# A change to a kernel

A Trainium2 kernel in raw Bass. Each change is traced through the code before it is run; then its result is given, and at the end why.

## The inputs

From the reference program:

~~~python
D_MODEL = 1024
BATCH = 1
SEQ = 2048
DEPTH = 1
DEC_BATCH = 1
DEC_SEQ = 64
PAST_LEN = 1024
CHUNK = 64
D_CONV = 1024
CONV_W = 31
N_HEADS = 16
N_KV_HEADS = 4
HEAD_DIM = 64
GROUP = N_HEADS // N_KV_HEADS
D_ATTN = N_HEADS * HEAD_DIM
IDX_HEADS = 8
IDX_DIM = 64
TOPK_MAX = 256
N_BUCKETS = 32
MAX_DIST = 128
Q_BLOCK = 128
EPS = 1e-6
SPLITS = (2 * D_CONV, D_CONV, D_ATTN, N_KV_HEADS * HEAD_DIM, N_KV_HEADS * HEAD_DIM, D_ATTN,
          IDX_HEADS * IDX_DIM, IDX_DIM, IDX_HEADS, 2 * D_MODEL)
D_IN = 2 * D_CONV + D_CONV + 2 * D_ATTN + 2 * N_KV_HEADS * HEAD_DIM + IDX_HEADS * IDX_DIM + IDX_DIM + IDX_HEADS + 2 * D_MODEL
kernel_name = 'hybrid_conformer_dsa_stream_step'
_drawn_inputs = setup_inputs
def setup_inputs(seed: int = 0) -> dict:
    key = jax.random.key(seed)
    ks = jax.random.split(key, 22)
    def n(k, shape, s):
        return jax.random.normal(k, shape, jnp.float32) * s
    return {
        'x_prompt': n(ks[0], (BATCH, SEQ, D_MODEL), 1.0),
        'x_sample': n(ks[1], (DEC_BATCH, DEC_SEQ, D_MODEL), 1.0),
        'c_prompt': n(ks[2], (BATCH, D_MODEL), 1.0),
        'c_sample': n(ks[3], (DEC_BATCH, D_MODEL), 1.0),
        'cache_k': n(ks[4], (DEPTH, DEC_BATCH, PAST_LEN, N_KV_HEADS, HEAD_DIM), 1.0),
        'cache_v': n(ks[5], (DEPTH, DEC_BATCH, PAST_LEN, N_KV_HEADS, HEAD_DIM), 1.0),
        'cache_kidx': n(ks[6], (DEPTH, DEC_BATCH, PAST_LEN, IDX_DIM), 1.0),
        'state_conv': n(ks[7], (DEPTH, DEC_BATCH, CONV_W - 1, D_CONV), 0.5),
        'rel_bias': n(ks[8], (N_BUCKETS, N_HEADS), 0.5),
        'ada_w': n(ks[9], (DEPTH, D_MODEL, 3 * D_MODEL), D_MODEL ** -0.5),
        'ada_b': n(ks[10], (DEPTH, 3 * D_MODEL), 0.02),
        'norm_pre': 1.0 + n(ks[11], (DEPTH, D_MODEL), 0.05),
        'norm_post': 1.0 + n(ks[12], (DEPTH, D_MODEL), 0.05),
        'w_in': n(ks[13], (DEPTH, D_MODEL, D_IN), D_MODEL ** -0.5),
        'conv_w': n(ks[14], (DEPTH, CONV_W, D_CONV), CONV_W ** -0.5),
        'conv_b': n(ks[15], (DEPTH, D_CONV), 0.02),
        'conv_ln_g': 1.0 + n(ks[16], (DEPTH, D_CONV), 0.05),
        'conv_ln_b': n(ks[17], (DEPTH, D_CONV), 0.02),
        'w_conv_out': n(ks[18], (DEPTH, D_CONV, D_MODEL), D_CONV ** -0.5),
        'w_attn_out': n(ks[19], (DEPTH, D_ATTN, D_MODEL), D_ATTN ** -0.5),
        'w_out': n(ks[20], (DEPTH, D_MODEL, D_MODEL), D_MODEL ** -0.5),
    }
def setup_inputs(seed=0):
    import zlib
    import numpy as np
    out = dict(_drawn_inputs(seed))
    spreads = {}
    factors = {'conv_b': 3.937, 'conv_ln_b': 5.993}
    for name, (base, spread) in spreads.items():
        noise = np.random.default_rng([zlib.crc32(name.encode()), seed]).standard_normal(out[name].shape)
        drawn = base * np.exp(spread * noise) if base else spread * noise
        out[name] = __import__('jax').numpy.asarray(drawn.astype(out[name].dtype))
    for name, factor in factors.items():
        out[name] = (out[name] * factor).astype(out[name].dtype)
    return out
~~~

## The kernel

This version passes the check below. Parts that the changes do not touch are left out, as marked.

~~~python
import math
from contextlib import ExitStack
import numpy as np
import concourse.bass as bass
from concourse import mybir
F32 = mybir.dt.float32
F32R = mybir.dt.float32r
BF16 = mybir.dt.bfloat16
F16 = mybir.dt.float16
I32 = mybir.dt.int32
ALU = mybir.AluOpType
ACT = mybir.ActivationFunctionType
AX = mybir.AxisListType
ds = bass.ds
P = 128
D = 1024
KC = D // P
SEQ, DEC, PAST = 2048, 64, 1024
T = SEQ + DEC
NT = SEQ // P
# ... lines 21 to 23 left out
HEADS, KV, HD = 16, 4, 64
GROUP = HEADS // KV
# ... lines 26 to 29 left out
KEYS = SEQ + PAST + DEC
SKEYS = PAST + DEC
# ... lines 32 to 39 left out
ROWW = 2 * KV * HD + HD + IH
UPAD = STATE + SEQ + STATE + DEC
YW = UPAD - STATE
NEAR = 2 * P
BROW = NEAR + P - 1
NEG = -1e30
LOWEST = -3.0e38
MASKPAD = 64
KPAD = KEYS + MASKPAD
W = T // 2
# ... lines 50 to 61 left out
    half = NB // 2
# ... lines 63 to 72 left out
class Memory:
    def __init__(self, nc, ctx):
        self.nc, self.ctx = nc, ctx
        sb = lambda n, s, d=F32: ctx.enter_context(nc.sbuf_tensor(n, s, d))
        self.ident = sb("ident", [P, P])
        self.mean_ones = sb("mean_ones", [P, P])
        self.fold = sb("fold", [P, HD])
        self.ones = sb("ones", [P, 1])
        self.vecs = sb("vecs", [P, KC, NROWS])
        self.mod = sb("mod", [P, 3, KC, 2])
        self.mod_a = sb("mod_a", [P, KC, 2])
        self.gate_g = sb("gate_g", [P, KC, 2])
        self.rstd = sb("rstd", [P, NT + 1])
        self.wi = sb("wi", [P, NT + 1, IH])
        self.psum = [ctx.enter_context(nc.psum_tensor(f"psum{i}", [P, 2048], F32)) for i in range(2)]
# ... lines 88 to 93 stand in the diff
        self.end = self.base + size - 64
    def bank(self, n):
        return self.psum[n // 4][:, (n % 4) * 512:(n % 4 + 1) * 512]
    def signals(self, ctx, prefix):
# ... lines 98 to 101 left out
        def sem(name):
            held.append(self.nc.alloc_semaphore(name=prefix + name))
            return held[-1]
        ctx.callback(clear)
        return sem
    def high(self, parts):
        return (self.end - sum((int(np.prod(shape[1:])) * mybir.dt.size(dt) + 63) // 64 * 64 for shape, dt in parts)) // 64 * 64
    def layout(self, name, parts, at=None):
        at, out = self.base if at is None else at, []
        self.at = {}
        for k, (shape, dt) in enumerate(parts):
            size = int(np.prod(shape[1:])) * mybir.dt.size(dt)
            self.at[f"{name}{k}"] = at
            out.append(self.nc.alloc_sbuf_tensor_at(f"{name}{k}", shape, dt, offset=at))
            at += (size + 63) // 64 * 64
        assert at <= self.end, (name, at - self.end)
        return out
def setup_stage(nc, mem, x, w, scr):
    with ExitStack() as ctx:
        sem = mem.signals(ctx, "setup_")
        NA, AB = 6, 3
        parts = mem.layout("su", [
# ... lines 124 to 129 left out
        kc, kic, kct, kict, onehot, relb, brow, silu_c, ss, newton, wraw, mrow = parts[4 + AB:]
        s_vec, s_cache, s_bias = sem("vec"), sem("cache"), sem("bias")
# ... lines 132 to 136 left out
        s_ct, s_cte, s_store, s_b, s_be = sem("ct"), sem("cte"), sem("store"), sem("b"), sem("be")
# ... lines 138 to 141 left out
        def _(sp):
# ... lines 143 to 166 left out
        def _(act):
# ... lines 168 to 187 left out
        def _(pool):
# ... lines 189 to 304 left out
def row_stage(nc, mem, x, w, out, scr, xall, whi, wlo):
    with ExitStack() as ctx:
        sem = lambda n: ctx.enter_context(nc.semaphore("row_" + n))
        parts = mem.layout("rw", [([P, NT + 1, D], F32), ([P, KC, ROWW], F32R), ([P, KC, ROWW], F32R)]
                           + [([P, KC, P], F32)] * 2 + [([P, KC, P], F32R)] * 4
                           + [([P, ROWW], F32)] * 2 + [([P, 3, P], F32)] * 2)
        h, stage, kt = parts[3:5], parts[9:11], parts[11:13]
        half_acts = [([P, KC, W], F32R)] * 2
        kept = mem.layout("ha", half_acts, at=mem.high(half_acts))
        assert mem.high(half_acts) >= mem.base + sum((int(np.prod(part.shape[1:])) * 4 + 63) // 64 * 64 for part in parts)
        KEEP = W // P
        early = mem.layout("eq", [([P, KC, P], F32R)] * 4 + [([P, KC, P], F32)] * 4)
# ... lines 317 to 332 left out
        HALF = ROWW // 2
        WI = KVW + HD
        NTL = NT + 1
        tr = mem.psum[0][:, 0:D]
        zs = [[mem.bank(2 + 2 * b + k)[:, 0:HALF] for k in range(2)] for b in range(2)]
# ... lines 338 to 344 left out
            def high(t):
                act.wait_ge(s_h, t + 1)
                if t == 0:
                    act.wait_ge(mem.s_bias, 16)
                    act.wait_ge(mem.s_cache, 48)
                if t >= KEEP + 2:
                    act.wait_ge(s_mm, t - 1)
                    act.wait_ge(s_hid[t % 2], 32 * ((t - KEEP) // 2))
                if t == KEEP + 2:
                    act.wait_ge(s_tail, 32)
                nc.scalar.copy(parts_of(t)[0], h[t % 2][:]).then_inc(s_hi, 1)
# ... lines 356 to 505 left out
    def __init__(self, sections):
        self.sections, self.first = sections, [0]
        for _, steps in sections:
            self.first.append(self.first[-1] + steps)
# ... lines 510 to 520 left out
    def __init__(self, nc, sem, raw, whi, wlo, psum, ones):
        self.ones = ones[:].unsqueeze(2).to_broadcast([P, KC, P])
        self.nc, self.raw, self.whi, self.wlo, self.psum = nc, raw, whi, wlo, psum
        self.s_raw = [sem("raw0"), sem("raw1")]
        self.s_hi, self.s_split, self.s_mm, self.s_read = sem("hi"), sem("split"), sem("mm"), sem("read")
    def load(self, engine, b, before, src):
        if is_later(before):
            engine.wait_ge(self.s_split, 2 * before + b - 1)
        engine.dma_start(self.raw[b][:], src).then_inc(self.s_raw[b], 16)
# ... lines 530 to 537 left out
    def product(self, pe, b, before, ahi, alo, ready=None):
# ... lines 539 to 550 left out
    def __init__(self, engine, sem, done=0):
        self.engine, self.sem, self.done = engine, sem, done
# ... lines 553 to 556 left out
class Search:
    SCALAR = (15, 12, 14, 11, NT, 4, 3)
    VECTOR = (13, 9, 7, 2, 6, 10, 8, 5)
    ROUNDS = 32
    def __init__(self):
        order = self.SCALAR + self.VECTOR
        self.column = {t: j for j, t in enumerate(order)}
        assert sorted(order) == list(range(2, NT + 1))
def part_of(scores, t):
    return scores[:, score_offset(t):score_offset(t) + keys_of(t)[1]]
def count_signs(nc, act, search, scores, r, junks, cells, s_cand, s_sign):
    act.wait_ge(s_cand, r + 1)
    done = len(search.SCALAR) * r
    for k, t in enumerate(search.SCALAR):
# ... lines 571 to 573 left out
        nc.scalar.activation(junks[(done + k) % 2][:, 0:keys_of(t)[1]], part_of(scores, t), ACT.Sign,
                             bias=cells["candidate"][:, j:j + 1].bitcast(F32), scale=-1.0, accum_out=cells["count"][:, j:j + 1]).then_inc(s_sign, 1)
def select_keys(nc, dve, search, s_chain, s_cand, s_sign, scores, masks, cells, junk, equal, rank):
# ... lines 577 to 587 left out
    def reach(tiles, threshold, compare=ALU.is_lt):
        done = chain.done
# ... lines 590 to 615 left out
    plain, low, next_low, high, carry = (limbs[:, k, :] for k in range(5))
# ... lines 617 to 651 left out
def gate_stage(nc, mem, w, scr, kept, early):
    total = score_offset(NT) + SKEYS
    search = Search()
    with ExitStack() as ctx:
        sem = mem.signals(ctx, "gate_")
        ntk = NT - 1
        parts = mem.layout("gt", [([P, total], F32)] + [([P, W], F32)] * 4 + [([P, KC, P], F32)] * 2 + [([P, KC, P], F32R)] * 4)
# ... lines 659 to 662 left out
        at = mem.at["gt10"] + 4 * KC * P
        ki, *rest = mem.layout("gs", [([P, KEYS], F32R)] + [([P, QB, P], F32R)] * 4, at=at)
        qhi, qlo = rest[0:2], rest[2:4]
        ki_raw = nc.alloc_sbuf_tensor_at("gs_raw", [P, KEYS], F32, offset=at + KIW)
        assert at + 2 * KIW <= mem.high([([P, KC, W], F32R)] * 2)
        late = mem.layout("gl", [([P, W], F32)] + [([P, SEQ], BF16)] * 3 + [([P, SEQ], F16)]
                          + [([P, ntk], F32)] * 3 + [([P, ntk], I32)] * 4 + [([P, 1], I32), ([P, 5, ntk], I32)], at=at)
        ustage, junk, equal, junk2, rank = late[0:5]
        cells = {"count": late[5], "goal": late[6], "short": late[7], "value": late[8],
# ... lines 672 to 677 stand in the diff
        qi_hi = [nc.alloc_sbuf_tensor_at(f"gq_hi{b}", [P, W], F32R, offset=mem.base + (4 * total + 63) // 64 * 64 + 4 * W * b) for b in range(2)]
        qi_lo = [nc.alloc_sbuf_tensor_at(f"gq_lo{b}", [P, W], F32R, offset=mem.base + (4 * total + 63) // 64 * 64 + 4 * W * (2 + b)) for b in range(2)]
        relu = stage[2:4]
        UW, YH = STATE + SEQ + STATE + DEC - W, SEQ + STATE + DEC - W
        (masks, *conv) = mem.layout("cv", [([P, total + MASKPAD], BF16)] + [([P, UW], F32)] * 4 + [([P, YH], F32)] * 4)
# ... lines 683 to 687 left out
        s_second, s_ki, s_kis, s_qhi = sem("second"), sem("ki"), sem("kis"), sem("qhi")
        s_early, s_wfirst = sem("early"), [sem("wfirst0"), sem("wfirst1")]
# ... lines 690 to 696 left out
        s_qst, s_q = [sem("qst0"), sem("qst1")], [sem("q0"), sem("q1")]
        s_dot, s_relu, s_acc = sem("dot"), sem("relu"), sem("acc")
        s_chunk, s_wst, s_wld = sem("chunk"), [sem("wst0"), sem("wst1")], [sem("wld0"), sem("wld1")]
        s_store = [sem("store0"), sem("store1")]
# ... lines 701 to 708 left out
        QI, FRONT, E = 8, 6, 2
        order = ([("gm", i) for i in range(FRONT // 2)] + [("u", i) for i in range(KC)] + [("gm", i) for i in range(FRONT // 2, KC)]
                 + [(kind, i) for kind in ("gc", "ga", "q") for i in range(KC // 2)])
        pairs = [(half, kind, i) for half in range(2) for kind, i in order]
        half_pairs = len(order)
        BLOCKS = 2 * half_pairs
        PAIR0 = (QI - E) // 2
# ... lines 716 to 721 stand in the diff
            width = keys_of(t)[1]
            n = -(-width // 1024)
            return [(k * (width // n), width // n) for k in range(n)]
        dots_after = [0]
        for t, g in units:
# ... lines 727 to 753 left out
        def _(sp):
            def load(n):
                b = n % 2
                if n >= E + 4:
                    sp.wait_ge(pr.s_split, n - E - 1)
                if n >= QI + 2:
                    keep(n - QI - 2)
                if n < QI + BLOCKS:
                    sp.dma_start(raw[b][:], weights(n)).then_inc(pr.s_raw[b], 16)
# ... lines 763 to 780 left out
            def queries(k):
                t, g = units[k]
                n = P if t < NT else DEC
                if k == 0:
                    sp.wait_ge(s_kis, 2)
                for b in range(2):
                    sp.wait_ge(s_qst[b], 64 if (t + 1) * P <= W else 128)
                if k >= 2:
                    sp.wait_ge(s_dot, dots_after[k - 1])
                for part, name in ((qhi, "qih"), (qlo, "qil")):
                    for half in range(2):
                        sp.dma_start(part[k % 2][half * HD:(half + 1) * HD, :, 0:n].bitcast(F32),
                                     scr[name].rearrange("(h d) t -> d h t", d=HD)[:, QB * g:QB * (g + 1), t * P:t * P + n]).then_inc(s_q[k % 2], 16)
# ... lines 794 to 812 left out
            def conv_load(k):
                half, c = k // 4, 2 * (k % 4)
                for c, e in ((c, 2 * (k % 2)), (c + 1, 2 * (k % 2) + 1)):
# ... lines 816 to 818 left out
                    else:
                        sp.dma_start(u[e][:, 0:STATE + SEQ - W], rows[:, W - STATE:SEQ]).then_inc(s_uload[k % 2], 16)
                        sp.dma_start(u[e][:, UW - DEC:UW], rows[:, SEQ:T]).then_inc(s_uload[k % 2], 16)
# ... lines 822 to 831 left out
            for k in range(8):
                if k + 1 == 4:
                    sp.wait_ge(s_ustore, 16 * 2 * KC)
                if k:
# ... lines 836 to 841 stand in the diff
        @block.gpsimd
        def _(pool):
            def store(m):
                half, _, i = pairs[m]
# ... lines 846 to 877 left out
        def _(pe):
# ... lines 879 to 909 left out
            for k, (t, g) in enumerate(units):
                key0, width = keys_of(t)
                pe.wait_ge(s_q[k % 2], 64 * (k // 2 + 1))
                for h in range(QB):
                    for o, w_ in pieces_of(t):
                        if count >= 2:
                            pe.wait_ge(s_relu, count - 1)
                        for at, m in widths(0, w_):
                            keys = ki[:, key0 + o + at:key0 + o + at + m]
# ... lines 919 to 1058 left out
        def _(dve):
# ... lines 1060 to 1099 left out
            for k in range(8):
# ... lines 1101 to 1114 left out
                for k_ in range(CONV_W):
                    for e, (c, mine, to) in enumerate(both):
# ... lines 1117 to 1122 left out
                            ins = nc.vector.scalar_tensor_tensor(to[:, 0:width], mine[:, k_:k_ + width], tap, to[:, 0:width], ALU.mult, ALU.add)
                        ins.then_inc(s_tap, 1)
                        if step in gated_at:
# ... lines 1126 to 1132 stand in the diff
    RING = 3
    TILES = [t for k in range(NT // 2) for t in (k, NT - 1 - k)] + [NT]
    def __init__(self):
        self.units = [(g, t) for g in range(KV) for t in self.TILES]
        self.blocks = [-(-keys_of(t)[1] // P) for _, t in self.units]
        self.first, self.pairs = [], []
# ... lines 1139 to 1164 left out
        self.end = len(self.pairs) + self.LAG + 4
        self.steps = range(self.begin, self.end)
        self.chunks_at = {s: [x[1:] for x in placed if x[0] == s] for s in self.steps}
        done = [max(x[0] for x in placed if x[1] == u) for u in range(len(self.units))]
        at = lambda when: {s: [u for u, w in enumerate(when) if w == s] for s in self.steps}
# ... lines 1170 to 1189 left out
    def queries(self, u):
        return P if self.units[u][1] < NT else DEC
    def near(self, u):
# ... lines 1193 to 1197 left out
    def chunks(self, u):
        width = keys_of(self.units[u][1])[1]
        last = self.near(u)[0]
        rest = width - last
        n = -(-rest // 512)
        size = 320 if self.units[u][1] == NT else 512
        out = [(k, min(size, rest - k)) for k in range(0, rest, size)]
        assert len(out) == n
# ... lines 1206 to 1212 stand in the diff
    NTL = NT + 1
    VB = (SEQ + PAST) // P + 1
    GW = GROUP * HD
    VW = HD + 1
# ... lines 1217 to 1249 stand in the diff
        s_q, s_ga, s_st = [sem("q0"), sem("q1")], [sem(f"ga{i}") for i in range(3)], [sem("st0"), sem("st1")]
# ... lines 1251 to 1261 stand in the diff
        def buffer_free(engine, u):
            if u >= 3:
                engine.wait_ge(s_S, plan.last[u - 3] + 1)
        @block.sync
        def _(sp):
            def group(g):
                cols = slice(g * HD, (g + 1) * HD)
                if g >= 1:
                    sp.wait_ge(s_ktmp, 4 * g)
                    sp.wait_ge(s_kst, g)
                if g >= 2:
                    end = NTL * (g - 1) - 1
# ... lines 1274 to 1290 stand in the diff
                if g:
                    heads = slice(g * GROUP, (g + 1) * GROUP)
                    sp.dma_start(bias[g % 2][:], scr["bias"][heads, P - 1:P - 1 + P * (BROW - 1)]
                                 .rearrange("h (q r) -> q h r", r=BROW - 1)[:, :, 0:NEAR]).then_inc(s_brow, 16)
                    bias_columns(g)
            def bias_columns(g):
                heads = slice(g * GROUP, (g + 1) * GROUP)
                for d in range(2):
                    at = NEAR - 1 - P * d
                    sp.dma_start(btl[g % 2][:, d, :].rearrange("p (h q) -> p h q", h=GROUP).bitcast(F32),
                                 scr["biasT"][heads, at:at + P * (BROW - 1)]
                                 .rearrange("h (k r) -> k h r", r=BROW - 1)[:, :, 0:P]).then_inc(s_b, 16)
            def queries(u):
                g, t = units[u]
                n = plan.queries(u)
                if u >= 2:
                    sp.wait_ge(s_query, 2 * (u - 1))
                for half in range(2):
                    sp.dma_start(qraw[u % 2][half * HD:(half + 1) * HD, 0:GROUP * n].rearrange("d (h t) -> d h t", h=GROUP),
                                 scr["q"][g * GW:(g + 1) * GW, t * P:t * P + n].rearrange("(h d) t -> d h t", d=HD)).then_inc(s_q[u % 2], 16)
            def gates(u):
# ... lines 1312 to 1315 left out
                sp.dma_start(ga[u % 3][:, :, 0:n],
                             scr["ga"][g * GW:(g + 1) * GW, t * P:t * P + n].rearrange("(c p) t -> p c t", p=P)).then_inc(s_ga[u % 3], 16)
            def store(u):
                g, t = units[u]
                n = plan.queries(u)
                sp.wait_ge(s_gate, u + 1)
                sp.dma_start(scr["a"][g * GW:(g + 1) * GW, t * P:t * P + n].rearrange("(c p) t -> p c t", p=P),
                             astage[u % 2][:, :, 0:n]).then_inc(s_st[u % 2], 16)
            for s in plan.steps:
# ... lines 1325 to 1331 stand in the diff
                for u in plan.gates_at[s]:
                    gates(u)
            for b in range(2):
# ... lines 1335 to 1384 stand in the diff
                nc.gpsimd.tensor_tensor(q2[u % 3][0:HD, :], qraw[u % 2][0:HD, :], qhi[u % 3][0:HD, :].bitcast(F32), ALU.subtract).then_inc(s_query, 1)
            def nears(u, piece=None):
                g, t = units[u]
                width, n, c0 = plan.near(u)
# ... lines 1389 to 1398 stand in the diff
                        pool.wait_ge(s_ring, plan.slot[("max",) + before + (len(plan.chunks(before[0])) - 1,)] + 1)
                    if width > n and h < 2:
                        nc.gpsimd.tensor_copy(near[e % 2][:, 0:width - n], masks[:, o:o + width - n])
                    nc.gpsimd.tensor_tensor(near[e % 2][:, width - n:width], bias[g % 2][:, h, c0:c0 + n],
# ... lines 1403 to 1415 stand in the diff
                u, mine = pairs[j]
                g, t = units[u]
                b = mine[k]
                n = GROUP * plan.queries(u)
                key0, width = keys_of(t)
                o = score_offset(t)
                keys = slice(key0 + b * P, key0 + (b + 1) * P)
                dst = st[j % 2][:, k, 0:n]
                if k == 0 and j >= 2:
# ... lines 1425 to 1430 stand in the diff
                nc.tensor.matmul(dst, k2[g % 2][0:VW, keys], q2[u % 3][0:VW, 0:n], start=False, stop=False)
                d = b - (plan.blocks[u] - 2)
                if d >= 0:
                    if u % NTL == 0:
                        pe.wait_ge(s_bias, 2 * g + 2)
# ... lines 1436 to 1442 left out
            def values(j, k):
# ... lines 1444 to 1448 left out
                if k == 0:
                    pe.wait_ge(s_plo, j + 1)
                    if b == 0:
                        if u >= 1:
                            pe.wait_ge(s_acc, u)
                        if u % NTL == 0:
                            pe.wait_ge(s_vst, 3 * g + 3)
                end = b == plan.blocks[u] - 1
# ... lines 1457 to 1502 left out
                    last = nc.tensor.transpose(bank(("cols", u))[:, c * n:(c + 1) * n], orow[u % 2][0:n, c * P:(c + 1) * P], mem.ident[0:n, 0:n])
                last.then_inc(s_rp, 1)
            pe.wait_ge(s_set, POOL_SET + DVE_SET)
# ... lines 1506 to 1522 left out
                for u in plan.cols_at[s]:
                    columns(u)
# ... lines 1525 to 1538 stand in the diff
                if j is not None:
                    u, mine = pairs[j]
                    n = GROUP * plan.queries(u)
# ... lines 1542 to 1546 left out
                    nc.scalar.activation(phi[j % 3][:, 0:len(mine), 0:n], src, ACT.Exp).then_inc(s_phi, 1)
                for u in plan.shift_at[s]:
# ... lines 1549 to 1552 left out
                    nc.scalar.copy(q2[u % 3][HD:VW, 0:n], bank(("shift", u))[HD:VW, 0:n]).then_inc(s_aux, 1)
                for u in plan.copy_at[s]:
# ... lines 1555 to 1558 left out
                    nc.scalar.copy(accs[u % 2][:, 0:n], acc[0:VW, 0:n]).then_inc(s_acc, 1)
        @block.vector
        def _(dve):
            nc.vector.memset(masks[:, total:total + MASKPAD], NEG).then_inc(s_set, 1)
            nc.vector.tensor_copy(ident_r[:], mem.ident[:]).then_inc(s_set, 1)
# ... lines 1564 to 1582 stand in the diff
                k, w = plan.chunks(u)[c]
                o = score_offset(t) + k
                r = plan.slot[("max", u, h, c)]
                e = GROUP * u + h
                if c == len(plan.chunks(u)) - 1:
                    dve.wait_ge(s_near, e + 1)
# ... lines 1589 to 1596 left out
                nc.vector.tensor_tensor_reduce(out=junk[r % 2][:, 0:w], in0=bank(("max", u, h, c))[:, 0:w], in1=other, scale=1.0, scalar=LOWEST,
                                               op0=ALU.add, op1=ALU.max, accum_out=mx[:, u % 2, h, c:c + 1]).then_inc(s_ring, 1)
            def negate(u):
                n = len(plan.chunks(u))
                dve.wait_ge(s_ring, plan.slot[("max", u, GROUP - 1, n - 1)] + 1)
                if u >= 2:
                    dve.wait_ge(s_zp, u - 1)
                nc.vector.tensor_reduce(zs[u % 2][:, :, HD], mx[:, u % 2, :, 0:n], axis=AX.X, op=ALU.max, negate=True).then_inc(s_neg, 1)
# ... lines 1605 to 1623 left out
                nc.vector.tensor_tensor(astage[u % 2][:, :, 0:n], bank(("cols", u))[:, 0:2 * n].rearrange("p (c q) -> p c q", c=2),
                                        ga[u % 3][:, :, 0:n], ALU.mult).then_inc(s_gate, 1)
# ... lines 1626 to 1643 left out
def branch_stage(nc, mem, x, w, out, scr):
# ... lines 1645 to 1648 left out
    BLOCKS = [(r, k, k % 2) for r in range(len(runs)) for k in range(KC)]
    HALVES = 2 * KC
    with ExitStack() as ctx:
        sem = lambda n: ctx.enter_context(nc.semaphore("br_" + n))
        parts = mem.layout("br", [([P, KC, W], F32R)] * 4 + [([P, KC, P], F32)] * 2 + [([P, KC, P], F32R)] * 4
# ... lines 1654 to 1669 left out
        s_first = [sem(f"first{c}") for c in range(KC)]
        s_fhi, s_flo = sem("fhi"), sem("flo")
        s_second, s_acts, s_merged = sem("second"), sem("acts"), sem("merged")
        s_gate, s_old, s_store = [sem("gate0"), sem("gate1")], [sem("old0"), sem("old1")], [sem("store0"), sem("store1")]
# ... lines 1674 to 1754 left out
            def high(q):
                half, at = q // NCH, cols(q)
                act.wait_ge(s_out, q + 1)
                nc.scalar.copy(acts[half][0][:, :, at], y[half][:, :, at]).then_inc(s_nhi, 1)
# ... lines 1759 to 1966 left out
def output_stage(nc, mem, x, out, scr, ready):
    with ExitStack() as ctx:
        sem = lambda n: ctx.enter_context(nc.semaphore("out_" + n))
        whi, wlo, gain, mhi0, mlo0, xt0 = ready
        parts = mem.layout("ou", [([P, KC, P], F32R)] * 2 + [([P, D], F32)] * 3 + [([P, 2], F32)] * 4, at=mem.base + 2 * KC * W * 4)
# ... lines 1972 to 1975 left out
        s_m, s_x, s_store = [sem("m0"), sem("m1")], [sem("x0"), sem("x1")], [sem("store0"), sem("store1")]
# ... lines 1977 to 1997 left out
        def _(sp):
            sp.wait_ge(mem.s_last, 32)
            def load(t, b, before):
                n = DEC if sample(t) else P
                if is_later(before):
                    sp.wait_ge(s_mm, t - 1)
                if b or is_later(before):
                    sp.dma_start(mlo[b][:, :, 0:n].bitcast(F32),
                                 scr["m2"].rearrange("(c p) t -> p c t", p=P)[:, :, ds(t * P, n)]).then_inc(s_m[b], 16)
                if is_later(before):
                    sp.wait_ge(s_y, t - 1)
                src = x["x_sample"][0] if sample(t) else x["x_prompt"][0, ds(t * P, P), :]
                if b or is_later(before):
                    sp.dma_start(xt[b][0:n, :], src).then_inc(s_x[b], 16)
            tiles(sp, load)
        @block.scalar
        def _(act):
            nc.scalar.preload_act_table(ACT.Sqrt)
            def high(t, b, before):
                act.wait_ge(s_m[b], 16 * (before + b))
                nc.scalar.copy(mhi[b][:], mlo[b][:].bitcast(F32)).then_inc(s_hi, 1)
# ... lines 2019 to 2027 left out
        def _(dve):
            def low(t, b, before):
# ... lines 2030 to 2057 left out
        def _(pe):
# ... lines 2059 to 2071 left out
        def _(pool):
            def store(t, b, before):
                pool.wait_ge(s_y, t + 1)
                dst, n = (out["y_sample"], DEC) if sample(t) else (out["y_prompt"][ds(t * P, P), :], P)
                pool.dma_start(dst, yt[b][0:n, :]).then_inc(s_store[b], 16)
            tiles(pool, store)
            pool.wait_ge(s_store[0], 16 * (NT // 2 + 1))
            pool.wait_ge(s_store[1], 16 * (NT // 2))
def build(nc, x, w, out, scr, upto=99, probe=None):
    with ExitStack() as ctx:
        mem = Memory(nc, ctx)
        xall, whi, wlo = setup_stage(nc, mem, x, w, scr)
# ... lines 2084 to 2094 stand in the diff
            output_stage(nc, mem, x, out, scr, ready)
SCRATCH = {"k": (KV * HD, KEYS), "ki": (HD, KEYS), "bias": (HEADS, P * BROW), "biasT": (HEADS, P * BROW + NEAR), "hhi": (P, KC, T), "hlo": (P, KC, T),
           "qih": (IH * HD, T), "qil": (IH * HD, T), "q": (D, T), "u": (D, T), "y": (D, YW), "gm": (2 * D, T), "gc": (D, T), "ga": (D, T),
           "a": (D, T), "m": (D, T), "m2": (D, T), "ws": (56, 2, P, KC * P), "rows": (HEADS, 2 * BROW)}
# ... lines 2099 to 2115 left out
    for name, shape, _ in OUTPUTS:
# ... lines 2117 to 2122 left out
~~~

## The check

Each version is built for the chip and then run in the instruction-level simulator with its race detector on. The run must end, and the outputs must be finite and agree with the reference within bounds. A version can fail by a data race, a semaphore race, a deadlock, NaN or inf, wrong values, a read of memory that it has not written, or a refusal by the build. The simulator fills memory that was never written with NaN and refuses most reads of bytes that still belong to an earlier tile.

## Change 1, to the kernel above

~~~diff
--- before.py
+++ after.py
@@ -88,6 +88,10 @@
         self.s_bias = nc.alloc_semaphore(name="bias_rows")
         self.s_cache = nc.alloc_semaphore(name="cache_rows")
         self.s_last = nc.alloc_semaphore(name="last_merged")
+        self.s_front = nc.alloc_semaphore(name="front_keys")
+        self.s_keys = nc.alloc_semaphore(name="first_keys")
+        self.s_near = nc.alloc_semaphore(name="first_bias")
+        self.s_first = [nc.alloc_semaphore(name=f"first_queries{u}") for u in range(2)]
         self.base = (nc.sbuf_base + 63) // 64 * 64
         size = nc.sbuf_usable_end - self.base - 64
         ctx.enter_context(nc.sbuf_tensor("arena", [P, size // 4 - 16], F32))
@@ -672,6 +676,9 @@
                  "candidate": late[9], "taken": late[10], "flip": late[11], "bit": late[12], "limbs": late[13]}
         assert mem.at["gl13"] + 20 * ntk <= mem.high([([P, KC, W], F32R)] * 2)
         junks = (junk2, rank)
+        ustage_end = mem.at["gl1"]
+        first = FirstGroup(nc, mem)
+        assert first.at >= ustage_end
         ahi, alo = kept
         early_hi, early_lo, early_raw = early
         second = mem.layout("gb", [([P, KC, W], F32R)] * 2)
@@ -716,6 +723,7 @@
         u_done = [sum(1 for p in pairs[:m] if p[1] == "u") for m in range(len(pairs) + 1)]
         o_done = [m - u_done[m] for m in range(len(pairs) + 1)]
         TAPS = 2 * (CONV_W + 1)
+        FETCH_AT = 6
         tiles = list(range(2, NT + 1))
         units = [(t, g) for t in tiles for g in range(IH // QB)]
         def pieces_of(t):
@@ -836,6 +844,11 @@
                     conv_store(k - 1)
                 if k + 1 < 8:
                     conv_load(k + 1)
+                if k == FETCH_AT:
+                    for b in range(2):
+                        sp.wait_ge(s_store[b], 16 * o_done[half_pairs])
+                    sp.wait_ge(mem.s_bias, 48)
+                    first.load(sp, scr)
             conv_store(7)
             for b in range(2):
                 sp.wait_ge(s_ystore[b], 16 * KC)
@@ -1126,7 +1139,30 @@
                             gated(gated_at[step])
                         step += 1
                 dve.wait_ge(s_tap, base + TAPS)
-    return masks
+    return masks, first
+class FirstGroup:
+    FRONT = KPAD // 2
+    def __init__(self, nc, mem):
+        self.nc, self.mem = nc, mem
+        end = mem.high([([P, KC, W], F32R)] * 2)
+        after = (end + 4 * (KPAD - KEYS) - 4 * KPAD) // 64 * 64
+        self.at = after - 4 * GROUP * P * 2 - 4 * GROUP * NEAR
+        self.end = after + 4 * KPAD
+        assert after + 4 * KEYS <= end
+        *self.qraw, self.bias, self.keys = mem.layout("fg", [([P, GROUP * P], F32)] * 2 + [([P, GROUP, NEAR], F32), ([P, KPAD], F32R)], at=self.at)
+    def load(self, sp, scr):
+        mem, cut, qraw, bias, keys = self.mem, self.FRONT, self.qraw, self.bias, self.keys
+        for half in range(2):
+            sp.dma_start(keys[half * HD:(half + 1) * HD, 0:cut].bitcast(F32), scr["k"][0:HD, 0:cut]).then_inc(mem.s_front, 16)
+        for u in range(2):
+            t = AttentionPlan.TILES[u]
+            for half in range(2):
+                sp.dma_start(qraw[u][half * HD:(half + 1) * HD, :].rearrange("d (h t) -> d h t", h=GROUP),
+                             scr["q"][0:GROUP * HD, t * P:(t + 1) * P].rearrange("(h d) t -> d h t", d=HD)).then_inc(mem.s_first[u], 16)
+        sp.dma_start(bias[:], scr["bias"][0:GROUP, P - 1:P - 1 + P * (BROW - 1)]
+                     .rearrange("h (q r) -> q h r", r=BROW - 1)[:, :, 0:NEAR]).then_inc(mem.s_near, 16)
+        for half in range(2):
+            sp.dma_start(keys[half * HD:(half + 1) * HD, cut:KEYS].bitcast(F32), scr["k"][0:HD, cut:KEYS]).then_inc(mem.s_keys, 16)
 class AttentionPlan:
     LAG = 2
     MOST = 4
@@ -1206,7 +1242,7 @@
         return out + [(rest, last)]
     def pair(self, s):
         return s if 0 <= s < len(self.pairs) else None
-def attention_stage(nc, mem, x, out, scr, masks):
+def attention_stage(nc, mem, x, out, scr, masks, first):
     total = score_offset(NT) + SKEYS
     plan = AttentionPlan()
     units, pairs = plan.units, plan.pairs
@@ -1217,33 +1253,25 @@
     Q4 = GROUP * P
     with ExitStack() as ctx:
         sem = lambda n: ctx.enter_context(nc.semaphore("att_" + n))
-        parts = mem.layout("at", [([P, total + MASKPAD], BF16)]
-                           + [([P, KPAD], F32R)] * 4
-                           + [([P, VB, 2, VW], F32R)] * 2
-                           + [([P, VB, HD], F32)]
-                           + [([P, GROUP, NEAR], F32)] * 2
-                           + [([P, 2, Q4], F32R)] * 4
-                           + [([P, Q4], F32)] * 2
-                           + [([P, Q4], F32R)] * 6
-                           + [([P, 2, 512], F32)] * 3
-                           + [([P, 2, 512], F32R)] * 3
-                           + [([P, 512], F32)] * 2 + [([P, 512], BF16)] * 2
-                           + [([VW, Q4], F32)] * 2 + [([P, GW], F32)] * 2
-                           + [([P, 2, P], F32)] * 5
-                           + [([P, GROUP, VW], F32R)] * 2
-                           + [([P, Q4], BF16), ([P, P], F32R)]
-                           + [([P, 2, GROUP, 4], F32), ([P, 2, GROUP], F32)])
-        masks_, kst, k2, vst, vraw = parts[0], parts[1:3], parts[3:5], parts[5:7], parts[7]
-        bias, bth, btl = parts[8:10], parts[10:12], parts[12:14]
-        qraw, qhi, q2 = parts[14:16], parts[16:19], parts[19:22]
-        prob, phi = parts[22:25], parts[25:28]
-        near, junk = parts[28:30], parts[30:32]
-        accs, orow = parts[32:34], parts[34:36]
-        ga, astage = parts[36:39], parts[39:41]
-        zs, ident4, ident_r = parts[41:43], parts[43], parts[44]
-        mx, rinv = parts[45:47]
-        plo = [nc.alloc_sbuf_tensor_at(f"at_plo{i}", [P, 2, 512], F32R, offset=mem.at[f"at{22 + i}"]) for i in range(3)]
-        ktmp = nc.alloc_sbuf_tensor_at("at_ktmp", [P, KPAD // 2], F32R, offset=mem.at["at7"])
+        before = mem.layout("at", [([P, total + MASKPAD], BF16)] + [([P, KPAD], F32R)] * 3 + [([P, VB, 2, VW], F32R)] * 2
+                            + [([P, VB, HD], F32), ([P, GROUP, NEAR], F32), ([P, 2, Q4], F32R)]
+                            + [([P, GW], F32)] * 2 + [([P, GROUP, VW], F32R)] + [([P, 2, GROUP, 4], F32), ([P, 2, GROUP], F32)])
+        ktmp = nc.alloc_sbuf_tensor_at("at_ktmp", [P, KPAD // 2], F32R, offset=mem.at["at6"])
+        assert mem.at["at13"] + 8 * GROUP <= first.at
+        (_, kst1, *k2), vst, vraw, bias1, bth0, orow, zs0, (mx, rinv) = (before[0:4], before[4:6], before[6], before[7], before[8], before[9:11],
+                                                                    before[11], before[12:14])
+        qraw, bias0, kst0 = first.qraw, first.bias, first.keys
+        rest = mem.layout("az", [([P, 2, 512], F32)] * 3 + [([P, 2, 512], F32R)] * 3
+                          + [([P, 2, Q4], F32R)] * 3 + [([P, Q4], F32R)] * 6
+                          + [([P, 512], F32)] * 2 + [([P, 512], BF16)] * 2 + [([VW, Q4], F32)] * 2
+                          + [([P, 2, P], F32)] * 5 + [([P, GROUP, VW], F32R), ([P, Q4], BF16), ([P, P], F32R)],
+                          at=(first.end + 63) // 64 * 64)
+        prob, phi, (bth1, *btl) = rest[0:3], rest[3:6], rest[6:9]
+        qhi, q2, near, junk, accs = rest[9:12], rest[12:15], rest[15:17], rest[17:19], rest[19:21]
+        ga, astage, zs1, ident4, ident_r = rest[21:24], rest[24:26], rest[26], rest[27], rest[28]
+        kst, bias, bth, zs = [kst0, kst1], [bias0, bias1], [bth0, bth1], [zs0, zs1]
+        plo = [nc.alloc_sbuf_tensor_at(f"at_plo{i}", [P, 2, 512], F32R, offset=mem.at[f"az{i}"]) for i in range(3)]
+        ktmp0 = nc.alloc_sbuf_tensor_at("at_ktmp0", [P, KPAD], F32R, offset=mem.at["az0"])
         st = [mem.psum[0][:, k * 1024:(k + 1) * 1024].rearrange("p (b n) -> p b n", b=2) for k in range(2)]
         acc, ring = mem.bank(4), [mem.bank(5 + k) for k in range(plan.RING)]
         s_v, s_k, s_b = sem("v"), sem("k"), sem("b")
@@ -1251,11 +1279,10 @@
         s_set, s_vst, s_ktmp, s_kst, s_bias, s_query, s_near = (sem(n) for n in ("set", "vst", "ktmp", "kst", "bias", "query", "near"))
         s_rp, s_ring, s_S, s_phi, s_plo, s_pv = (sem(n) for n in ("rp", "ring", "S", "phi", "plo", "pv"))
         s_neg, s_zp, s_aux, s_acc, s_ri, s_gate = (sem(n) for n in ("neg", "zp", "aux", "acc", "ri", "gate"))
-        POOL_SET, DVE_SET = 4, 5
+        POOL_SET, DVE_SET = 4, 4
         low = slice(HD, P)
-        s_k2, s_pad, s_front, s_brow, s_fhi = (sem(n) for n in ("k2", "pad", "front", "brow", "fhi"))
-        FRONT = KPAD // 2
-        ktmp0 = nc.alloc_sbuf_tensor_at("at_ktmp0", [P, KPAD], F32R, offset=mem.at["at22"])
+        s_k2, s_pad, s_brow, s_fhi = (sem(n) for n in ("k2", "pad", "brow", "fhi"))
+        FRONT = first.FRONT
         block = ctx.enter_context(nc.Block())
         def bank(key):
             return ring[plan.turn[key] % plan.RING]
@@ -1274,17 +1301,10 @@
                     sp.wait_ge(s_S, plan.last[end] + 1)
                     sp.wait_ge(s_near, GROUP * (end + 1))
                 if g == 0:
-                    sp.dma_start(kst[0][0:HD, 0:FRONT].bitcast(F32), scr["k"][0:HD, 0:FRONT]).then_inc(s_front, 16)
-                    sp.dma_start(kst[0][low, 0:FRONT].bitcast(F32), scr["k"][0:HD, 0:FRONT]).then_inc(s_front, 16)
-                    queries(0)
-                    sp.wait_ge(mem.s_bias, 48)
-                    sp.dma_start(bias[0][:], scr["bias"][0:GROUP, P - 1:P - 1 + P * (BROW - 1)]
-                                 .rearrange("h (q r) -> q h r", r=BROW - 1)[:, :, 0:NEAR]).then_inc(s_brow, 16)
-                for half in range(2):
-                    cut = slice(0 if g else FRONT, KEYS)
-                    sp.dma_start(kst[g % 2][half * HD:(half + 1) * HD, cut].bitcast(F32), scr["k"][g * HD:(g + 1) * HD, cut]).then_inc(s_k, 16)
-                if g == 0:
                     bias_columns(0)
+                else:
+                    for half in range(2):
+                        sp.dma_start(kst[g % 2][half * HD:(half + 1) * HD, 0:KEYS].bitcast(F32), scr["k"][g * HD:(g + 1) * HD, 0:KEYS]).then_inc(s_k, 16)
                 sp.dma_start(vraw[:, 0:NT, :], out["v_prompt"].rearrange("(i p) d -> p i d", p=P)[:, :, cols]).then_inc(s_v, 16)
                 sp.dma_start(vraw[:, NT:VB - 1, :], x["cache_v"][0, 0].rearrange("(i p) g d -> p i (g d)", p=P)[:, :, cols]).then_inc(s_v, 16)
                 sp.dma_start(vraw[0:DEC, VB - 1, :], out["v_sample"][:, cols]).then_inc(s_v, 16)
@@ -1325,7 +1345,7 @@
                 if s in plan.group_at:
                     group(plan.group_at[s])
                 for u in plan.queries_at[s]:
-                    if u:
+                    if u >= 2:
                         queries(u)
                 for u in plan.store_at[s]:
                     store(u)
@@ -1335,50 +1355,65 @@
                 sp.wait_ge(s_st[b], 16 * (len(units) // 2))
         @block.gpsimd
         def _(pool):
+            nc.gpsimd.memset(vraw[DEC:P, VB - 1, :], 0.0).then_inc(s_vst, 1)
+            pool.wait_ge(s_vst, 1)
             for b in range(2):
                 nc.gpsimd.memset(zs[b][:].bitcast(F32), 0.0).then_inc(s_set, 1)
                 nc.gpsimd.memset(vst[b][:].rearrange("p v s d -> p (v s) d")[:, :, HD:VW].bitcast(F32), 0.0).then_inc(s_set, 1)
-            def group_values(g):
+            def so_far(g, k):
+                pool.wait_ge(s_near, GROUP * (NTL * (g - 1) + k) + 2)
+            def values_high(g, k):
                 b = g % 2
-                pool.wait_ge(s_near, GROUP * (NTL * (g - 1) + 8) + 2 if g else GROUP)
-                if g == 0:
-                    pool.wait_ge(s_bias, 2)
+                so_far(g, k)
                 nc.gpsimd.memset(vraw[DEC:P, VB - 1, :], 0.0).then_inc(s_vst, 1)
                 pool.wait_ge(s_vst, 3 * g + 1)
                 pool.wait_ge(s_v, 48 * (g + 1))
                 if g >= 2:
                     pool.wait_ge(s_pv, plan.last[NTL * (g - 1) - 1] + 1)
                 nc.gpsimd.tensor_copy(vst[b][:, :, 0, 0:HD], vraw[:]).then_inc(s_vst, 1)
-                if g < 2:
+                if g == 1:
                     nc.gpsimd.memset(vst[b][:, :, 0, HD:VW].bitcast(F32), 1.0)
+                pool.wait_ge(s_vst, 3 * g + 2)
+            def values_low(g, k=None):
+                b = g % 2
+                if g:
+                    so_far(g, k)
                 pool.wait_ge(s_vst, 3 * g + 2)
                 nc.gpsimd.tensor_tensor(vst[b][:, :, 1, 0:HD], vraw[:], vst[b][:, :, 0, 0:HD].bitcast(F32), ALU.subtract).then_inc(s_vst, 1)
                 pool.wait_ge(s_vst, 3 * g + 3)
-            def group_keys(g, c):
+            def keys_high(g, k, c):
                 b = g % 2
-                pool.wait_ge(s_near, GROUP * (NTL * (g - 1) + 9 + c) + 2)
+                so_far(g, k)
                 if c == 0:
-                    pool.wait_ge(s_k, 32 * (g + 1))
+                    pool.wait_ge(s_k, 32 * g)
+                if g == 1 and c == 0:
+                    nc.gpsimd.memset(k2[1][HD:VW, :].bitcast(F32), 1.0).then_inc(s_set, 1)
+                    pool.wait_ge(s_set, POOL_SET + DVE_SET + 1)
                 cols = slice(c * (KPAD // 2), (c + 1) * (KPAD // 2))
                 nc.gpsimd.tensor_copy(k2[b][0:HD, cols], kst[b][0:HD, cols].bitcast(F32))
                 nc.gpsimd.tensor_copy(ktmp[low, :], kst[b][low, cols].bitcast(F32)).then_inc(s_ktmp, 1)
                 pool.wait_ge(s_ktmp, 4 * g + 2 * c + 1)
+            def keys_low(g, k, c):
+                b = g % 2
+                so_far(g, k)
+                cols = slice(c * (KPAD // 2), (c + 1) * (KPAD // 2))
                 nc.gpsimd.tensor_tensor(kst[b][low, cols], kst[b][low, cols].bitcast(F32), ktmp[low, :].bitcast(F32), ALU.subtract).then_inc(s_ktmp, 1)
                 pool.wait_ge(s_ktmp, 4 * g + 2 * c + 2)
-            def group_high(g):
+            def group_high(g, k):
                 b = g % 2
-                pool.wait_ge(s_near, GROUP * (NTL * (g - 1) + 11) + 2)
+                so_far(g, k)
                 pool.wait_ge(s_ktmp, 4 * g + 4)
                 nc.gpsimd.tensor_copy(kst[b][0:HD, :], kst[b][0:HD, :].bitcast(F32)).then_inc(s_kst, 1)
                 pool.wait_ge(s_kst, g + 1)
-            def group_bias(g):
+            def bias_high(g):
+                pool.wait_ge(s_b, 32 * (g + 1))
+                nc.gpsimd.tensor_copy(bth[g % 2][:], btl[g % 2][:].bitcast(F32)).then_inc(s_bias, 1)
+            def bias_low(g):
                 b = g % 2
-                pool.wait_ge(s_b, 32 * (g + 1))
-                nc.gpsimd.tensor_copy(bth[b][:], btl[b][:].bitcast(F32)).then_inc(s_bias, 1)
                 pool.wait_ge(s_bias, 2 * g + 1)
                 nc.gpsimd.tensor_tensor(btl[b][:], btl[b][:].bitcast(F32), bth[b][:].bitcast(F32), ALU.subtract).then_inc(s_bias, 1)
             def queries(u):
-                pool.wait_ge(s_q[u % 2], 32 * (u // 2 + 1))
+                pool.wait_ge(mem.s_first[u] if u < 2 else s_q[u % 2], 32 * max(u // 2, 1))
                 buffer_free(pool, u)
                 nc.gpsimd.tensor_copy(qhi[u % 3][:], qraw[u % 2][:]).then_inc(s_query, 1)
                 pool.wait_ge(s_query, 2 * u + 1)
@@ -1389,10 +1424,10 @@
                 o = score_offset(t) + keys_of(t)[1] - width
                 last = len(plan.chunks(u)) - 1
                 if u % NTL == 0:
-                    pool.wait_ge(s_brow, 16 * (g + 1))
+                    pool.wait_ge(s_brow if g else mem.s_near, 16 * max(g, 1))
                 for h in range(GROUP):
                     if h == 2 and piece:
-                        piece(u // NTL + 1)
+                        piece(u // NTL + 1, u % NTL)
                     e = GROUP * u + h
                     if e >= 2:
                         before = (u, h - 2) if h >= 2 else (u - 1, h + 2)
@@ -1403,13 +1438,18 @@
                                             masks[:, o + width - n:o + width], ALU.add).then_inc(s_near, 1)
             queries(0)
             nears(0)
-            group_bias(0)
-            group_values(0)
-            parts_of_group = {8: group_values, 9: lambda g: group_keys(g, 0), 10: lambda g: group_keys(g, 1), 11: group_high, 12: group_bias}
-            for u in range(len(units)):
-                if u:
-                    queries(u)
-                    nears(u, parts_of_group.get(u % NTL) if u // NTL + 1 < KV else None)
+            pool.wait_ge(s_set, POOL_SET + DVE_SET)
+            nc.gpsimd.memset(vst[0][:, :, 0, HD:VW].bitcast(F32), 1.0)
+            bias_low(0)
+            queries(1)
+            values_low(0)
+            nears(1)
+            parts_of_group = {6: values_high, 7: values_low, 8: lambda g, k: keys_high(g, k, 0), 9: lambda g, k: keys_low(g, k, 0),
+                              10: lambda g, k: keys_high(g, k, 1), 11: lambda g, k: keys_low(g, k, 1), 12: group_high,
+                              13: lambda g, k: (bias_high(g), bias_low(g))}
+            for u in range(2, len(units)):
+                queries(u)
+                nears(u, parts_of_group.get(u % NTL) if u // NTL + 1 < KV else None)
         @block.tensor
         def _(pe):
             def scores(j, k):
@@ -1425,6 +1465,8 @@
                     pe.wait_ge(s_phi, j - 1)
                 if j == 0 and k == 0:
                     pe.wait_ge(s_k2, 1)
+                if u == NTL:
+                    pe.wait_ge(s_set, POOL_SET + DVE_SET + 1)
                 nc.tensor.matmul(dst, kst[g % 2][:, keys], qhi[u % 3][:, 0:n], start=True, stop=False)
                 if j == plan.first[u] and k == 0:
                     pe.wait_ge(s_aux, u + 1)
@@ -1525,14 +1567,19 @@
         @block.scalar
         def _(act):
             nc.scalar.preload_act_table(ACT.Exp)
-            act.wait_ge(s_front, 32)
+            act.wait_ge(mem.s_front, 32)
             nc.scalar.copy(kst[0][0:HD, 0:FRONT], kst[0][0:HD, 0:FRONT].bitcast(F32)).then_inc(s_fhi, 1)
-            act.wait_ge(s_k, 32)
+            act.wait_ge(mem.s_keys, 32)
             nc.scalar.copy(kst[0][0:HD, FRONT:KEYS], kst[0][0:HD, FRONT:KEYS].bitcast(F32)).then_inc(s_kst, 1)
             act.wait_ge(s_fhi, 1)
             act.wait_ge(s_kst, 1)
             act.wait_ge(s_pad, 1)
             nc.scalar.copy(k2[0][0:HD, :], kst[0][0:HD, :].bitcast(F32)).then_inc(s_k2, 1)
+            act.wait_ge(s_b, 32)
+            nc.scalar.copy(bth[0][:], btl[0][:].bitcast(F32)).then_inc(s_bias, 1)
+            act.wait_ge(s_v, 48)
+            act.wait_ge(s_vst, 1)
+            nc.scalar.copy(vst[0][:, :, 0, 0:HD], vraw[:]).then_inc(s_vst, 1)
             act.wait_ge(s_set, POOL_SET + DVE_SET)
             for s in plan.steps:
                 j = plan.pair(s)
@@ -1564,19 +1611,19 @@
             nc.vector.tensor_copy(ident4[:].rearrange("p (h q) -> p h q", h=GROUP), mem.ident[:].unsqueeze(1).to_broadcast([P, GROUP, P])).then_inc(s_set, 1)
             for b in range(2):
                 nc.vector.memset(kst[b][:, KEYS:KPAD].bitcast(F32), 0.0).then_inc(s_pad, 1)
-            nc.vector.memset(k2[0][HD:VW, :].bitcast(F32), 1.0).then_inc(s_set, 1)
             half = FRONT
             for c in range(2):
                 cols = slice(c * half, (c + 1) * half)
+                if c:
+                    nc.vector.memset(k2[0][HD:VW, :].bitcast(F32), 1.0).then_inc(s_set, 1)
                 if c == 0:
-                    dve.wait_ge(s_front, 32)
+                    dve.wait_ge(mem.s_front, 32)
                 else:
                     dve.wait_ge(s_pad, 2)
-                    dve.wait_ge(s_k, 32)
+                    dve.wait_ge(mem.s_keys, 32)
                 nc.vector.tensor_copy(ktmp0[low, cols], kst[0][low, cols].bitcast(F32)).then_inc(s_ktmp, 1)
                 dve.wait_ge(s_ktmp, 2 * c + 1)
                 nc.vector.tensor_tensor(kst[0][low, cols], kst[0][low, cols].bitcast(F32), ktmp0[low, cols].bitcast(F32), ALU.subtract).then_inc(s_ktmp, 1)
-            nc.vector.memset(k2[1][HD:VW, :].bitcast(F32), 1.0).then_inc(s_set, 1)
             dve.wait_ge(s_set, POOL_SET + DVE_SET)
             def largest(u, h, c):
                 g, t = units[u]
@@ -2084,11 +2131,11 @@
         if upto >= 2:
             kept, early = row_stage(nc, mem, x, w, out, scr, xall, whi, wlo)
         if upto >= 4:
-            masks = gate_stage(nc, mem, w, scr, kept, early)
+            masks, first = gate_stage(nc, mem, w, scr, kept, early)
             if probe and upto == 4:
                 probe(nc, masks)
         if upto >= 6:
-            attention_stage(nc, mem, x, out, scr, masks)
+            attention_stage(nc, mem, x, out, scr, masks, first)
         if upto >= 7:
             ready = branch_stage(nc, mem, x, w, out, scr)
         if upto >= 8:
~~~

### Trace

1. Hunks in order.
- Memory: five new semaphores (`s_front`, `s_keys`, `s_near`, `s_first[0..1]`).
- gate_stage: builds `FirstGroup` and asserts `first.at >= ustage_end`. Sets `FETCH_AT = 6`. At k == 6 SP waits on `s_store` and `mem.s_bias`, then calls `first.load`.
- FirstGroup: places qraw x2, bias and keys just below the kept activations. Loads them from scr k, q and bias.
- attention_stage: the layout is split into "at" and "az" around that region. SP's group 0 loads of keys, near bias and first queries are dropped and queries start at u = 2. DVE_SET goes from 5 to 4.
- Pool: vraw pad memset moves to the front, group work is cut into pieces 6..13, the k2[1] ones row is set in `keys_high`.
- PE waits on `s_set` at u == NTL. ACT takes over `bth[0]` and `vst[0]` high. DVE moves the k2[0] memset between its two halves.

2. Does the "at"/"az" space fit? mem.high leaves 2*8*1056*4 = 67584 bytes. KEYS = 3136 and KPAD = 3200, so `after` = high + 256 - 12800 = high - 12544 and `first.at` = high - 20736. `after + 4*KEYS` = high, so that assert holds. The passing assert `at + 2 * KIW <= mem.high(...)`, with KIW as 4*3136, gives high >= at + 25088. Hence first.at >= at + 4352, against gl1 = at + 4224. That closes the gate assert.

3. The "az" part starts at high + 256, with 67328 bytes available. prob and phi take 24576, bth1/btl 12288, the six Q4 tiles 12288, near 4096, junk 2048, accs 4096, ga/astage 5120, zs1 1088, ident4 1024, ident_r 512. The sum is 67136, so 192 bytes remain.

4. "at": nears reads masks for t = 0, so total is taken as 128*136 + 1088 = 18496. The tiles are 37120 + 38400 + 26112 + 6400 + 4096 + 4096 + 2048 + 1088 + 128, which puts rinv at 119488, ending at 119520. For the same total, at = base + 115456, so first.at >= base + 119808. It fits. `mem.at` is reset by each layout, but "at6" and "at13" are read before "az" is laid out and "az{i}" after it. Indices 6, 9..12, 26..28 match the slices.

5. Set counts. DVE: masks, ident_r, ident4, k2[0] = 4. Pool: zs and vst for two b = 4. The ninth increment is Pool's k2[1] memset, awaited by Pool and by PE at u == NTL. It is emitted at u = 8, well before unit 17. No deadlock there.

6. Does `s_set` reaching 8 still cover the second half of ktmp0? The last DVE increment now comes before c = 1, and ktmp0 (12800 bytes) overlaps prob and 512 bytes of phi[0]. The first Exp needs scores. The u = 0 score path waits on `s_aux`, which needs the shift, `s_neg` and DVE's `largest(0)`, all after DVE's c = 1 work. PE must have issued that shift before blocking on `s_aux`, so kst[0] low is also ordered before the first score matmul. Closed by that chain.

7. s_vst in group 0: Pool memset 1, ACT copy (waits `s_v` 48 and `s_vst` 1) 2, Pool `values_low(0)` 3; PE waits 3. The ones memset of vst[0] follows `s_set` 8, hence the zero memset, and precedes the third increment on Pool. Group 1: 4, 5, 6. Its ktmp, which aliases vraw, is written at piece 8, after `values_low` at piece 7 is awaited.

8. Waits on moved loads: u = 2 uses `s_q[0]` 32; group 1 uses `s_k` 32 and `s_brow` 16; group 0 uses `mem.s_front` 32, `mem.s_keys` 32, `mem.s_near` 16 and `mem.s_first[u]` 32. Each equals the DMAs issued. The pad memset at KEYS:KPAD is disjoint from the DMA range. ACT's `s_bias` 1 then Pool's 2 match PE's 2g + 2. Group 1's vraw load against `values_low(0)` depends on `group_at`, which is left out.

9. Is the destination free when `first.load` runs? It overlaps late junk, equal, rank and cells. At k == 6 SP has gone through `conv_store(5)`. The convolution buffers overlay the scores, so selection has to be over before convolution starts. The "cv" layout ends near base + 72448, far below. No conflict appears.

10. Are the sources written? `scr["k"]` comes from before this stage, and bias has the wait of 48. For q, `first.load` reads t = TILES[0] = 0 and t = TILES[1] = NT - 1 = 15, rows 0:256. Tile 15 is columns 1920..2047. W = 1056, so those columns belong to half 1.

11. Which stores does the wait cover? `pairs` runs half 0 then half 1. Each half has gm 8, u 8, gc 4, ga 4, q 4 = 28 pairs, 20 of them not u. `o_done[half_pairs]` = 20, so SP waits for 320 on each `s_store[b]`. A non-u pair has two output blocks. With one DMA per block and buffer, 320 is reached at pair 27, the end of half 0. Both halves together give 640. The q rows 0:256 of half 1 are pair 28 + 24 = 52, which needs about 16*37 = 592. The code that issues these stores is left out; only if each buffer took one DMA every second pair would 320 mean everything.

12. Can another chain order pair 52's store before the read? SP's `s_ustore` wait at k = 3 covers only u stores, and pair 52 comes 14 pairs after the last u pair (38). The `s_tap` chain through k = 5 orders what DVE had gated by then. Stage buffer reuse would help only if later pairs were gated that early; `gated_at` is left out. If the 28 pairs were spread evenly over the eight trips, at 3.5 a trip, pair 52 would fall in the seventh trip, k = 6. SP, at k == 6, has not waited for that trip. The store is issued by ACT and the read by SP. The Trainium skill's page "DMA: Bandwidth & Descriptors" says that only a completion semaphore orders a DMA reading what an earlier one wrote, and queues give no such order.

13. Weighing: layout, counts and attention ordering hold. The weak access is the read of `scr["q"]` columns 1920:2048 under a wait that counts only first-half stores. The forecast is a DRAM race between ACT's store of half 1's q and SP's early fetch; stale or unwritten q would be its consequence. Uncertainty remains in the unseen `s_store` increments and `gated_at`.

Verdict before the run: it fails with a data race (chance of passing: 32 in 100).

### Result

The version produced NaN or inf.

~~~text
NonfiniteError: scratch_q has 32768 nan elements, 100%
~~~

## Trying a fix

Steps 10 to 12: `scratch_q` is `scr["q"]`, and 32768 is 256 rows by 128 columns, the read for one tile, likely tile 15. All of it is unwritten because `o_done[half_pairs]` stops at half 0. The wait has to count both halves' stores, through `o_done[len(pairs)]`.

~~~diff
--- before.py
+++ after.py
@@ -847,5 +847,5 @@
                 if k == FETCH_AT:
                     for b in range(2):
-                        sp.wait_ge(s_store[b], 16 * o_done[half_pairs])
+                        sp.wait_ge(s_store[b], 16 * o_done[len(pairs)])
                     sp.wait_ge(mem.s_bias, 48)
                     first.load(sp, scr)
~~~

The wait becomes 640 on each `s_store[b]`, so half 1's q has landed before `first.load`. The risk is a deadlock: the count rests on one increment per buffer and non-u pair in left-out code. Held at k = 6, SP has already issued `conv_store(5)` and `conv_load(7)`, so the last trip and the remaining stores likely run without it. A hidden fault in the new attention order remains possible; a pass is the likelier outcome. Chance of passing: 80 in 100.

The patched version passed the check.

The pass confirms that the awaited count was too low, and since the run ended, each `s_store[b]` does reach 640, which the left-out code had left open. The pass alone does not separate tile 0 from tile 15; the split at `W` and the order of `pairs` point to tile 15. The message does not name the tile, and the patched version was not run on a chip. The patch cures the fault but orders more than needed: the keys, the bias, tile 0's queries and `conv_store(6)` now wait too for the second half's last stores. Only tile 15's load needs a later count, and it could be split off after `conv_store(6)` with a wait of its own.

## Why change 1 failed

The rule is that a fetch must be ordered, directly or through a chain of waits, after the completion of the last write of every byte that it reads; where a count gives that order, the count must include that write. It follows from the code's own counts and from the Trainium skill's page on DMA, by which only the completion semaphore orders a read after a write. Before the change, attention's own `queries(0)` and `queries(1)` made these reads in a later block, after the gate stage. A chip could read stale or unwritten q too.

The trace in hindsight. Steps 10 to 12 found the place. Step 13 went wrong in forecasting a DRAM race and making "stale or unwritten q" only its consequence. It assumed, without following the order, that the detector would speak first.

Step 12 had the evidence. Its estimate, which rests on an assumed even spread of the pairs, puts pair 52 in the trip k = 6, while SP issues the fetch at k == 6 without waiting for that trip. The read therefore likely runs before the store. No earlier printed code fills those columns of `scr["q"]`, so a finiteness check on the source of the DMA meets NaN at once. The missing order is real as well, but it was not what was reported.

To carry over. When a fetch of a scratch tensor is moved earlier, map each fetched column range to the producer that stores it and check that the awaited count includes that producer, or that another chain of waits orders the fetch after it. If the read likely issues before the first store, expect NaN from unwritten memory ahead of a race report.
